# A change to a kernel

A Trainium2 kernel in raw Bass. Each change is traced through the code before it is run; then its result is given, and at the end why.

## The inputs

From the reference program:

~~~python
D_MODEL = 1024
BATCH = 1
SEQ = 256
DEPTH = 2
MLA_HEADS = 8
QK_NOPE = 64
QK_ROPE = 32
V_HEAD = 64
Q_LORA = 256
KV_LORA = 256
ROPE_THETA = 10000.0
ATTN_BLOCK = 128
SC_GROUPS = 8
SC_WIDTH = 512
SC_K = 3
CF_GROUPS = 8
CF_WIDTH = 512
CF_K = 31
GM_GROUPS = 4
GM_WIDTH = 512
GM_CHUNK = 128
N_BRANCH = 4
FFN_HIDDEN = -(-8 * D_MODEL // (3 * 256)) * 256
N_IN = Q_LORA + KV_LORA + QK_ROPE + 3 * SC_WIDTH + 2 * CF_WIDTH + 2 * GM_WIDTH + N_BRANCH * D_MODEL
EPS = 1e-6
CHUNK = 64
N_MEM = 256
NORM_EPS = 1e-6
NEG_INF = -1e30
RWKV_HEADS = 8
RWKV_HEAD_DIM = 64
RWKV_DIM = RWKV_HEADS * RWKV_HEAD_DIM
RWKV_DECAY_RANK = 64
RWKV_A_RANK = 64
RWKV_V_RANK = 32
RWKV_GATE_RANK = 128
RWKV_LNX_EPS = 1e-5 * RWKV_HEAD_DIM
RWKV_SIZES = (RWKV_DIM, RWKV_DIM, RWKV_DIM, RWKV_DECAY_RANK, RWKV_A_RANK, RWKV_GATE_RANK)
RWKV_COLS = sum(RWKV_SIZES)
DSA_HEADS = 8
DSA_HEAD_DIM = 64
DSA_DIM = DSA_HEADS * DSA_HEAD_DIM
IDX_HEADS = 8
IDX_DIM = 64
DSA_TOPK_MAX = 256
Q_BLOCK = 128
def setup_inputs(seed=0):
    out = dict(first_inputs(seed))
    for name, value in second_inputs(seed + 1).items():
        if name != "x":
            out[name + "_2"] = value
    return out
def setup_inputs(seed=0):
    import zlib
    import numpy as np
    out = dict(_drawn_inputs(seed))
    spreads = {}
    factors = {'mla_q_norm': 7.928,
     'mla_kv_norm': 5.704,
     'cf_conv_b': 2.674,
     'cf_ln_b': 4.345,
     'gm_ln_b': 3.812,
     'gm_bs': 5.0,
     'gate_b': 4.464,
     'norm_mix_2': 5.937,
     'rwkv_w2_2': 25.582,
     'rwkv_a0_2': 8.0,
     'rwkv_v0_2': 3.642,
     'rwkv_kk_2': 64.0,
     'rwkv_ka_2': 8.0,
     'rwkv_lnx_g_2': 64.0,
     'rwkv_lnx_b_2': 64.0,
     'dsa_q_norm_2': 55.007,
     'dsa_k_norm_2': 58.519,
     'idx_k_norm_2': 50.946,
     'norm_mem_2': 34.821,
     'mem_tok_norm_2': 31.7,
     'mem_q_norm_2': 33.262,
     'mem_k_norm_2': 33.202,
     'norm_ffn_2': 37.293,
     'moe_bias_2': 58.528,
     'rwkv_w0_2': 3.644}
    for name, (base, spread) in spreads.items():
        noise = np.random.default_rng([zlib.crc32(name.encode()), seed]).standard_normal(out[name].shape)
        drawn = base * np.exp(spread * noise) if base else spread * noise
        out[name] = jnp.asarray(drawn.astype(out[name].dtype))
    for name, factor in factors.items():
        out[name] = (out[name] * factor).astype(out[name].dtype)
    return out
~~~

## The kernel

This version passes the check below. Parts that the changes do not touch are left out, as marked.

~~~python
import numpy as np
from contextlib import ExitStack
import concourse.bass as bass
from concourse import mybir
S = 256
F32 = mybir.dt.float32
F32R = mybir.dt.float32r
I32 = mybir.dt.int32
U32 = mybir.dt.uint32
ALU = mybir.AluOpType
ACT = mybir.ActivationFunctionType
AXX = mybir.AxisListType.X
MUL, ADD, SUB, MAX, MIN = ALU.mult, ALU.add, ALU.subtract, ALU.max, ALU.min
# ... lines 14 to 37 left out
class Ring:
    def __init__(self, views):
        self.views, self.now, self.i = views, [None] * len(views), 0
    def take(self):
        n = len(self.views)
        i = next(j % n for j in range(self.i, self.i + n) if self.now[j % n] is None or self.now[j % n].out != "held")
# ... lines 44 to 49 left out
    def next(self, name, inc=1):
        if name not in self.sem:
            self.sem[name] = self.ctx.enter_context(self.nc.semaphore(name))
            self.count[name] = 0
        self.count[name] += inc
        return self.sem[name], self.count[name]
# ... lines 56 to 58 left out
    def wait_ge(self, *signals):
        for sem, value in flat(signals):
            if self.seen.get(sem.name, 0) < value:
                self.e.wait_ge(sem, value)
                self.seen[sem.name] = value
    def tick(self, ins):
        ins.then_inc(self.own)
        self.n += 1
        return self.own, self.n
def flat(signals):
    r = []
    for s in signals:
        if isinstance(s, list):
            r += flat(s)
        elif s is not None:
# ... lines 74 to 121 left out
C2 = float(np.float32(np.round((TWO_PI - C1) * 2**20) / 2**20))
C3 = float(TWO_PI - C1 - C2)
MAGIC = 12582912.0
CDE = float(np.exp(-0.5) / 2)
GELU = float(np.sqrt(2 / np.pi))
def build(nc, ctx, ins, out):
    P = Signals(nc, ctx)
# ... lines 129 to 144 left out
    RS = sb("RS", 4 * 48)
# ... lines 146 to 177 left out
    def big(off, *shape, dt=F32):
        n = int(np.prod(shape))
        assert off + n <= ARENA, (off, shape)
        placed[0] += 1
        v = nc.alloc_sbuf_tensor_at(f"b{placed[0]}_{off}", [128, n], dt, offset=arena_at + 4 * off)[:, :]
        if len(shape) == 1:
            return v
        if len(shape) == 2:
            return v.rearrange("p (a b) -> p a b", b=shape[1])
        if len(shape) == 3:
            return v.rearrange("p (a b c) -> p a b c", b=shape[1], c=shape[2])
        return v.rearrange("p (a b c d) -> p a b c d", b=shape[1], c=shape[2], d=shape[3])
    def big2(off, *shape):
        n = int(np.prod(shape))
        return [big(off, *shape, dt=F32R), big(off + n, *shape, dt=F32R)]
    def bc(ap, n):
        return ap.unsqueeze(1).broadcast_to([ap.shape[0], n, ap.shape[-1]])
# ... lines 195 to 197 left out
        st = Step(kind)
# ... lines 199 to 202 left out
        b.ps = b.v
# ... lines 204 to 234 left out
    def unit_of(src, m, n, rows=None):
        u = Step("unit")
        u.i = len(units)
        u.src, u.m, u.n, u.rows = src, m, n, rows
# ... lines 239 to 241 left out
        u.raw = P.next(f"w_raw{f}" if rows is None else f"w_rows{f}", 16)
# ... lines 243 to 260 left out
    def gemm(kind, banks, kt, rhs, rdy, fields, ending=False):
        wide = SLOT // (kt * 128) if kt <= 4 else 1
        for n, blocks in enumerate(banks):
# ... lines 264 to 269 left out
            for t, (arr, b) in enumerate(blocks):
                for k0, k1 in chunks(kt):
                    b0 = b - b % wide
                    key = (id(arr), b0, k0)
                    if held is None or held[0] != key:
# ... lines 275 to 284 left out
    def split(dst, src, rdy, fac=1.0):
        st = step("split")
        st.dst, st.src, st.rdy, st.fac = dst, src, rdy, fac
        st.hi, st.lo = P.next("sp_hi"), P.next("sp_lo")
# ... lines 289 to 291 left out
        o.src, o.nt, o.bk, o.wait, o.end = src, nt, a_bank(full=False), [], None
# ... lines 293 to 301 left out
        st = step("square")
        st.sc, st.src, st.t0, st.rdy = Scr.take(), o.src[:, t0:t0 + 2, :], t0, rdy
        st.done = P.next("square")
        o.wait.append(st)
        sums_pe(o, keep)
    def mean_rs(src, nt, scale, eps, rdy, final=1.0, o=None):
        if o is None:
# ... lines 309 to 315 left out
        st = mean(o, scale, eps, final)
        yield
        return spread(st)
    def mean(o, scale, eps, final=1.0):
        st = step("mean")
        st.o, st.scale, st.eps, st.final, st.sc = o, scale, eps, final, Scr.take()
        emptied(o.bk)
        st.rs = P.next("rs")
        return st
    def spread(mn):
        st = step("spread")
        st.bk, st.sc, st.rdy = a_bank(), mn.sc, mn.rs
        mn.sc.out = st.bk.full
        return st.bk
    def head_rs(kind, src, nt, scale, eps, rdy, fields, heads=2, floor=None):
        w = heads
        bk = a_bank(full=False)
# ... lines 333 to 339 left out
        hr = step("hrs")
        hr.bk, hr.sums, hr.sc, hr.n = bk, st.done, Scr.take(), nt * 2 * w
        hr.scale, hr.eps, hr.floor = scale, eps, floor
        emptied(bk)
        hr.rs = P.next("rs")
        yield
        done = []
        for t0 in range(0, nt, 2):
            st = step(kind)
            st.m, st.t0, st.w, st.bk, st.sc, st.rdy, st.src = min(2, nt - t0), t0, w, a_bank(), hr.sc, hr.rs, src
            fields(st)
            done.append(emptied(st.bk))
        hr.sc.out = st.bk.full
        return done
    def rmsnorm(src, nt, gkey, l, dst, rdy, war=None, o=None):
        bk = yield from mean_rs(src, nt, 1.0 / (128 * nt), 1e-6, rdy, o=o)
# ... lines 356 to 370 left out
    def next_head():
        stage_no[0] += 1
        if stage_no[0] < len(HEADS):
            off = HEADS[stage_no[0]][2]
            xg[0] = h2 if off is None else big2(off, 8, S)
# ... lines 376 to 380 left out
        st = step("x_parts")
        st.p, st.gains, st.rdy = p, [vec(key, l, 2 * p + u) for u in range(2)], x_ready[p]
        st.dst = [d[:, 2 * p:2 * p + 2, :] for d in xg[0]]
        st.hi, st.lo = [P.next("xp_hi") for _ in range(2)], [P.next("xp_lo") for _ in range(2)]
# ... lines 385 to 387 left out
    def x_low(xp):
        if xp is not None:
# ... lines 390 to 394 left out
    class Wide:
# ... lines 396 to 411 left out
        def take_out(self, fields, raw):
            then = []
            for n, (b, us, pieces) in enumerate(self.jobs):
# ... lines 415 to 417 left out
                if raw is not None:
# ... lines 419 to 421 left out
            while then:
                then = [g for g in [f() for f in then if f is not None] if g is not None]
    def raw_fields(st, raw):
        st.rsb = raw.rsb
# ... lines 426 to 428 left out
    def start(kind, banks, fields, parts):
# ... lines 430 to 441 left out
        raw.rhs, raw.rdy = kcols(xg[0]), dict(xg_rdy)
# ... lines 443 to 447 left out
        mn = mean(x_sums[0], 1.0 / 1024, 1e-6)
        w.part(parts[-1], 8)
        bk = spread(mn)
        st = step("rsb")
        st.bk, st.war = bk, list(rsb_read)
# ... lines 453 to 470 left out
    def normed_x(raw):
        toks, before = {}, None
# ... lines 473 to 475 left out
        for t in range(0, 8, 2):
# ... lines 477 to 481 left out
            if before is not None:
# ... lines 483 to 488 left out
    def residual_rms(m, rdy, fac, o):
        sums_pe(o)
        mn = mean(o, fac * fac / 1024, 1e-6, fac)
        bk = spread(mn)
# ... lines 493 to 516 left out
    def ld(queue, slot, dst, src, rdy=None):
        st = step("load")
        st.dst, st.src, st.rdy, st.queue = dst, src, rdy, queue
        st.done = P.next("ld_" + slot, 16)
        return st.done
    def take_up(dst, src, war=None):
# ... lines 523 to 525 left out
    def attention(nh, q, kk, scale, v, dst, dv, rdy, nks=(256, 256), pen=None):
        kept, turned, done = {}, {}, []
        for h in range(nh + 2):
            if h < nh:
                st = step("scores" if pen is None else "scores_pen")
                st.q, st.kk, st.nks, st.scale, st.rdy, st.pen = q(h), kk(h), nks, scale, rdy, pen
                st.bk, st.sc, st.st, st.su = a_bank(), Scr.take(), Stat.take(), Stat.take()
                st.p3 = pair(st.sc.v)
                if pen is None:
# ... lines 535 to 572 left out
        first.sc, first.sc2 = Scr.take(), Scr.take()
        first.pos, first.freq, first.ld = pos.partition_broadcast(128), freq, P.next("ld_pos", 16)
        done = []
# ... lines 576 to 587 left out
    def block1_mix(l):
# ... lines 589 to 607 left out
        zero = step("zeros")
# ... lines 609 to 735 left out
                    q_turn(qr.pop(0))
                yield
            st = step("values1")
            st.bks = [bank(Gb) for _ in range(2)]
            st.rhs, st.rdy, st.V, st.pieces = kcols([x[:, 2:4, :] for x in CP2]), ck, V, []
            for g in range(2):
                u = unit(w_ukv, 4 * g, 4, 0, 2)
                st.pieces.append([piece(u, 0, tb, 0, 2) for tb in range(2)])
            st.split_to = u.i + 1 + AHEAD
            for tb in range(2):
                st.bks[tb].full, st.bks[tb].at = st.pieces[1][tb].mark, st.bks[tb].i
                vd.append(emptied(st.bks[tb]))
            yield
        def rest():
            cd2 = []
            def to_cc(n, st):
                st.dst, st.src, st.war = ZS[:, 2 * n:2 * n + 2, 1:257], pair(st.bk.ps[:, :]), zero.zs
                cd2.append(emptied(st.bk))
            def to_x(n, st):
                st.z, st.c = ZS[:, 2 * n:2 * n + 2, 1:257], cd2[n]
                cd2[n] = emptied(st.bk)
            yield from paced(gemm("copy", pairs(wb, 4, 4), 8, rhs, hall, to_cc), W1R)
            yield from paced(gemm("times", pairs(wb, 8, 4), 8, rhs, hall, to_x), W1R)
            sd = []
            for t in range(4):
                st = step("short")
                st.t, st.l, st.sc, st.ZS, st.B, st.rdy, st.b = t, l, Scr.take(), ZS, Bc, list(cd2), list(bd)
                st.y = P.next("short_y")
                st.done = st.sc.out = P.next("short")
                sd.append(st.done)
            yield
            ud, vd = [], []
            def to_u(n, st):
                gelu_fields(st, 512, row(GU[:, 2 * n:2 * n + 2, :]), st.bk.ps[:, :])
                ud.append(st.done)
            yield from paced(gemm("gelu", pairs(wb, 20, 4), 8, rhs, hall, to_u), W1R)
            st = step("values2")
            st.bks = [bank(Gb) for _ in range(2)]
            st.rhs, st.rdy, st.pieces = rhs, hall, []
            st.k0s = range(0, 8, 2)
            for g in range(4):
                u = unit(ins["w_gv"][l], g, 1, 0, 8)
                st.pieces.append([piece(u, 0, tb, 0, 8) for tb in range(2)])
            st.split_to = u.i + 1 + AHEAD
            for tb in range(2):
                st.bks[tb].full, st.bks[tb].at = st.pieces[3][tb].mark, st.bks[tb].i
            vals = st
            for tb in range(2):
                st = step("gm_norm")
# ... lines 785 to 791 stand in the diff
            yield GW
            gd = []
            for g in range(4):
                st = step("gm_mix")
                st.g, st.bk, st.GV, st.WS, st.GR, st.GU, st.rdy, st.ws, st.gr, st.sc = g, a_bank(), GV, WS, GR, GU, vd, t_ws, t_gr, Scr.take()
                emptied(st.bk)
                st.u = ud
                st.done = st.sc.out = P.next("gm_mix")
                gd.append(st.done)
            yield
            late["s"] = split(BcS, Bc, sd)
            yield
            late["g"] = split(GUS, GU, gd)
            yield
        def gating():
            hb = step("half_bias")
            hb.sc, hb.l = Scr.take(), l
            hb.done = P.next("half_bias")
            gates = []
            yield from gemm("glu", pairs(wb, 16, 4), 8, rhs, hall, to_g)
            def to_gate(n, st):
                st.dst, st.hb, st.b = G[:, n:n + 1, :], hb.sc.v[:, n:n + 1], hb.done
                gates.append(emptied(st.bk))
            yield from gemm("gate1", [[(wb, b)] for b in range(28, 60)], 8, rhs, hall, to_gate)
            hb.sc.out = gates[-1]
            late["gates"] = gates
        weave([main(), rest(), conv()], WT1, gating(), FILL1)
        M = big(11264, 8, S)
        M2 = big2(13312, 8, S)
        mt = {}
        for b, (src, key, W) in enumerate(((BcS, "s", "w_o_sc"), (GUS, "g", "w_o_gm"), (CYS, "y", "w_o_cf"), (CP2, "o", "w_o_mla"))):
            gb = {"s": 1, "g": 3, "y": 2, "o": 0}[key]
            def to_m(n, st, b=b, gb=gb):
                st.b, st.M, st.G = b, row(M[:, 2 * n:2 * n + 2, :]), row(G[:, 8 * gb + 2 * n:8 * gb + 2 * n + 2, :])
                st.gates = [late["gates"], late["od"]]
                emptied(st.bk)
                if b == 0:
                    mt[n] = st.bk.out
                    return
                st.sc, st.m = Scr.take(), mt[n]
                st.done = st.sc.out = mt[n] = P.next("merge")
                if b == 3:
                    mt[n] = split([x[:, 2 * n:2 * n + 2, :] for x in M2], M[:, 2 * n:2 * n + 2, :], st.done)
            yield from gemm("merge", pairs(ins[W][l], 0, 8), 4, kcols(src), late[key], to_m)
        Y = big(0, 8, S)
        yd, ys = [], sums(Y, 8)
        gread = list(mt.values())
        yield from gemm_late("y_out", pairs(ins["w_out"][l], 0, 8), kcols(M2), {k: mt[k // 2] for k in range(8)}, y_out(Y, "npo", l, gread, ys, yd))
        residual_rms(Y, yd, 0.5, ys)
    def first_up(Wg, Wu, nt, F2, parts, side=None, read=None):
        fd, late = {}, []
        def to_f(j0):
            def f(n, st):
# ... lines 845 to 847 left out
                if read is not None:
# ... lines 849 to 860 left out
        beside = side(raw) if side is not None else iter(())
# ... lines 862 to 870 left out
    def ffn_up(Wg, Wu, nt, F2, hd, war, gate=None, rdy=None, j0=0):
        fd = {}
        def to_f(n, st):
# ... lines 874 to 877 left out
            if gate is not None:
# ... lines 879 to 902 left out
    after = []
# ... lines 904 to 916 left out
    def block2_mix(l):
# ... lines 918 to 920 left out
        CS = big(0, 15, S)
        CP = big(12032, 15, 257)
        zero = step("zero2")
        zero.CP, zero.rdy = CP, list(x_ready)
        zero.done = P.next("zero")
        md = []
        def mixed(st, t0, m, pp, srcs):
            st.CP, st.CS, st.t0, st.m, st.pp, st.srcs, st.l, st.zero = CP, CS, t0, m, pp, srcs, l, zero.done
# ... lines 929 to 1001 left out
        def rwkv():
# ... lines 1003 to 1028 left out
            kn = yield from head_rs("kk_norm", KK, 4, 1.0, 0.0, [st.done], kk_fields, floor=1e-24)
# ... lines 1030 to 1257 left out
        mt, done = {}, {}
# ... lines 1259 to 1286 left out
        def memory():
# ... lines 1288 to 1296 left out
            for t in range(0, 8, 2):
# ... lines 1298 to 1300 left out
                if first is not None:
# ... lines 1302 to 1310 left out
            yield from paced(gemm("copy", pairs(ins["mem_wkv_2"][l], 0, 4), 8, kcols(MH), dict(mh), to_k), W2K)
# ... lines 1312 to 1325 left out
        before = stage_end[0]
# ... lines 1327 to 1348 left out
        st = step("values3_out")
        st.bks, st.V, st.war = vals.bks, V, before
# ... lines 1351 to 1362 left out
    def block2_moe():
# ... lines 1364 to 1381 left out
        IDF, IDI = big(31344, 3, 35), big(31456, 3, 35, dt=I32)
# ... lines 1383 to 1475 left out
        def rows_unit(t, i, name, at, n):
            if t.rows is None:
# ... lines 1478 to 1590 left out
    def pe_program(e):
        E = Engine(e, own["pe"])
# ... lines 1593 to 1598 left out
        def turn(o, l):
            return e.transpose(o, l, IDENT[0:l.shape[0], 0:l.shape[0]])
        def gemm_step(st):
            E.wait_ge(st.bk.free)
            byk = isinstance(st.rdy, dict)
# ... lines 1604 to 1614 left out
        def wide(st):
            E.wait_ge(st.bk.free)
            for p in st.pieces:
                E.wait_ge(p.u.hi)
                E.wait_ge(p.u.lo)
                for k in range(st.k0, st.k1):
                    E.wait_ge(st.rdy[k])
                    c = slice(k * 128, (k + 1) * 128)
                    r = product(st.bk.ps[:, p.t * S:(p.t + 1) * S], (p.u.whi[:, c], p.u.wlo[:, c]), st.rhs(k), k + p.t == 0, k == 7 and p is st.pieces[-1])
# ... lines 1624 to 1987 left out
        table = dict(xt_turn=xt_turn, ranks=ranks, pick=pick, gather=gather, tile_gate=tile_up, tile_value=tile_up, tile_turn=tile_turn,
# ... lines 1989 to 1994 left out
        for st in steps:
            if st.kind in table:
                table[st.kind](st)
    def act_program(e):
        E = Engine(e, own["act"])
        made = [0]
        def high_parts(upto):
            for u in units[made[0]:upto]:
                E.wait_ge(u.raw)
                if u.split_after is not None:
# ... lines 2005 to 2007 left out
        def load(st):
# ... lines 2009 to 2011 left out
        def split_step(st):
            E.wait_ge(st.rdy)
            e.activation(st.dst[0], st.src, ACT.Copy, scale=st.fac).then_inc(st.hi[0])
# ... lines 2015 to 2018 left out
        def x_parts(st):
            E.wait_ge(st.rdy, t_vec)
            for u in range(2):
                e.activation(st.dst[0][:, u, :], x3[:, 2 * st.p + u, :], ACT.Copy, scale=st.gains[u]).then_inc(st.hi[u][0])
# ... lines 2023 to 2029 left out
        def y_out(st):
# ... lines 2031 to 2034 left out
            for u in range(2):
                ins = e.activation(st.dst[:, u, :], st.bk.ps[:, u * S:(u + 1) * S], ACT.Copy, scale=st.gains[u])
            ins.then_inc(st.bk.out[0])
        def up_gate(st):
            s = st.sc.v
            E.wait_ge(st.gp)
            e.activation(s[:, S:2 * S], s[:, 0:S], ACT.Tanh, scale=0.5).then_inc(st.th[0])
# ... lines 2042 to 2049 left out
        def glu(st):
            E.wait_ge(st.sc.free)
            E.wait_ge(st.bk.full)
            e.activation(st.sc.v, st.bk.ps[:, :], ACT.Tanh, scale=0.5).then_inc(st.bk.out[0])
# ... lines 2054 to 2065 left out
        def scores(st):
            E.wait_ge(st.max)
            E.wait_ge(st.sc.free, st.su.free)
            for b in range(2):
                ins = e.activation(st.p3[:, b, :], pair(st.bk.ps[:, :])[:, b, :], ACT.Exp, bias=st.st.v[:, 2 + b:3 + b],
                                   scale=float(st.scale), accum_out=st.su.v[:, b:b + 1])
# ... lines 2072 to 2088 left out
        def conv_z(st):
            E.wait_ge(st.sc.free)
            E.wait_ge(st.z)
            e.activation(pair(st.sc.v), st.CY[:, 2 * st.p:2 * st.p + 2, :], ACT.Tanh, scale=0.5).then_inc(st.th[0])
        def gelu(st):
# ... lines 2094 to 2098 left out
            e.activation(s, s, ACT.Tanh, scale=GELU).then_inc(st.th[0])
        def gate1(st):
            E.wait_ge(st.b)
            E.wait_ge(st.bk.full)
            e.activation(st.dst[:, 0, :], st.bk.ps[:, 0:S], ACT.Tanh, bias=st.hb, scale=0.5).then_inc(st.bk.out[0])
        def gate2(st):
            E.wait_ge(st.bk.full)
            e.activation(st.dst, st.bk.ps[:, 0:S], ACT.Tanh, scale=0.5).then_inc(st.bk.out[0])
        def up(st):
            E.wait_ge(st.sc.free)
            E.wait_ge(st.bk.full)
            e.activation(st.sc.v[:, 0:S], st.bk.ps[:, 0:S], ACT.Tanh, scale=0.5).then_inc(st.th[0])
        def rope_load(st):
            E.wait_ge(st.sc.free)
            e.dma_start(st.sc.v[:, 0:S].bitcast(I32), st.pos).then_inc(st.ld[0], 16)
# ... lines 2114 to 2122 left out
        def rw_low(st):
# ... lines 2124 to 2126 left out
            e.activation(st.tw.v[:, S:2 * S], st.CS[:, 14, :], ACT.Tanh, scale=0.5).then_inc(st.g0[0])
        def decay(st):
            hb, p = st.lo.hb.v, st.p
            for b, dst, o in ((st.bks[0], st.LW, 0), (st.bks[1], st.AA, 4)):
                E.wait_ge(st.lo.hbd, st.rdy)
                E.wait_ge(b.full)
                for u in range(2):
                    t = 2 * p + u
                    ins = e.activation(dst[:, t, :], b.ps[:, u * S:(u + 1) * S], ACT.Tanh, bias=hb[:, o + t:o + t + 1], scale=0.5)
# ... lines 2136 to 2142 left out
        def v_mix(st):
# ... lines 2144 to 2146 left out
            for u in range(2):
                t = 2 * st.p + u
                ins = e.activation(st.sc.v[:, u * S:(u + 1) * S], st.bk.ps[:, u * S:(u + 1) * S], ACT.Tanh, bias=st.hb.hb.v[:, 8 + t:9 + t], scale=0.5)
# ... lines 2150 to 2160 left out
        def rw_receptance(st):
            pr = st.pr
            E.wait_ge(pr.a2)
            e.activation(pr.LW[:, :, :], pr.CUM[:, :, :], ACT.Exp, scale=-1.0).then_inc(pr.e3x[0])
# ... lines 2165 to 2213 left out
        def index(st):
            s3 = st.sc.v[:, 0:2 * st.nk].rearrange("p (e s) -> p e s", e=2)
            E.wait_ge(st.sc.free)
            for h, b in enumerate(st.bks):
                E.wait_ge(b.full)
                e.activation(s3[:, h, :], b.ps[:, 0:st.nk], ACT.Relu, scale=0.125).then_inc(b.out[0])
# ... lines 2220 to 2233 left out
        def pick(st):
            E.wait_ge(st.war)
            E.wait_ge(st.bk.full)
            e.activation(st.t.SELT, st.bk.ps[:, 0:S], ACT.Copy)
            e.activation(st.t.GC, st.bk.ps[:, S:S + 1], ACT.Copy, scale=0.5).then_inc(st.bk.out[0])
        def gather(st):
            if st.z == 0:
                E.wait_ge(st.war)
                E.wait_ge(st.bk.full)
                e.activation(row(st.t.XG[0][:, 4 * st.c:4 * st.c + 4, :]), st.bk.ps[:, :], ACT.Copy).then_inc(st.bk.out[0])
        def tile_gate(st):
            E.wait_ge(st.sc.free)
            E.wait_ge(st.bk.full)
            e.activation(st.sc.v[:, 0:st.w], st.bk.ps[:, 0:st.w], ACT.Tanh, scale=0.5).then_inc(st.th[0])
        def tile_turn(st):
            E.wait_ge(st.war)
            E.wait_ge(st.bk.full)
            e.activation(row(st.FT[0]), st.bk.ps[:, 0:128 * st.n], ACT.Copy).then_inc(st.hi[0])
        def tile_down(st):
            E.wait_ge(st.war)
            for c, b in enumerate(st.bks):
                E.wait_ge(b.full)
                e.activation(st.DD[0][:, c * 512:(c + 1) * 512], b.ps[:, :], ACT.Copy).then_inc(st.hi[c][0])
        table = dict(xt_turn=xt_turn, pick=pick, gather=gather, tile_gate=tile_gate, tile_turn=tile_turn, tile_down=tile_down,
                     load=load, split=split_step, square=square, x_parts=x_parts, rsb=rsb, v_first=v_first, y_out=y_out, y_out_w=y_out, up_gate=up_gate, up_gate_w=up_gate, hsums=hsums, copy=copy, glu=glu, q=q, values1=values1, values3_out=values3_out,
                     scores=scores, scores_pen=scores_pen, att_turn=att_turn, conv_z=conv_z, gelu=gelu, gm_norm=gelu, gate1=gate1,
                     gate2=gate2, up=up, rope_load=rope_load, rope_table=rope_table, shift=shift, rw_low=rw_low, decay=decay, v_low=v_low, v_mix=v_mix,
                     rw_decay=rw_decay, rw_new_key=rw_new_key, rw_receptance=rw_receptance, rw_keys=rw_keys, g_turn=g_turn, g_w=g_w,
                     g_double=g_double, g_merge_z=g_merge_z, g_solve=g_solve, g_out=g_out, g_state=g_state, keys2=keys2, keys2_turn=keys2_turn,
                     index=index, route=route, gate_row=gate_row)
        for st in steps:
            if st.kind in HAS_UNITS:
                high_parts(st.split_to)
            if st.kind in table:
                table[st.kind](st)
    def dve_program(e):
        E = Engine(e, own["dve"])
        made = [0]
        rs_end = [None]
        def low_parts(upto):
            for u in units[made[0]:upto]:
                E.wait_ge(u.hi)
                if u.split_after is not None:
                    E.wait_ge(u.split_after.free)
                e.tensor_tensor(u.wlo, u.buf, u.whi.bitcast(F32), SUB).then_inc(u.lo[0])
            made[0] = max(made[0], min(upto, len(units)))
        def tt(o, a, b, op):
            return e.tensor_tensor(o, a, b, op)
        def ts(o, a, s1, s2, op0, op1=None):
            if s2 is None:
                return e.tensor_scalar(o, a, s1, None, op0)
# ... lines 2285 to 2318 stand in the diff
            if st.fac == 1.0:
                tt(st.dst[1], st.src, st.dst[0].bitcast(F32), SUB).then_inc(st.lo[0])
            else:
                stt(st.dst[1], st.src, st.fac, st.dst[0].bitcast(F32), MUL, SUB).then_inc(st.lo[0])
        def mean(st):
# ... lines 2324 to 2334 stand in the diff
            E.wait_ge(st.bk.full)
            E.wait_ge(st.sc.free)
            for u in range(2):
                ins = stt(s3[:, u, :], st.src[:, st.t + u, :], st.gains[u], st.bk.ps[:, 0:S], MUL, MUL)
            ins.then_inc(st.done[0])
        def x_low(st):
            xp = st.xp
            for u in range(2):
                E.wait_ge(xp.hi[u])
                stt(xp.dst[1][:, u, :], x3[:, 2 * xp.p + u, :], xp.gains[u], xp.dst[0][:, u, :].bitcast(F32), MUL, SUB).then_inc(xp.lo[u][0])
        def scaled_rsb(st):
            s3 = pair(st.sc.v)
            E.wait_ge(st.rdy, t_vec)
            E.wait_ge(st.sc.free)
            for u in range(2):
                ins = stt(s3[:, u, :], x3[:, st.t + u, :], st.gains[u], RSB[:, :], MUL, MUL)
            ins.then_inc(st.done[0])
        def copy_rs(st):
            E.wait_ge(st.rsb, st.war)
            E.wait_ge(st.bk.full)
            tt(st.dst, pair(st.bk.ps[:, :]), bc(RSB[:, :], 2), MUL).then_inc(st.bk.out[0])
        def shift_rs(st):
            E.wait_ge(st.rsb, st.zero)
            E.wait_ge(st.bk.full)
            for i, (dst, src) in enumerate(st.srcs):
                r = RSB[64 * i:64 * i + st.pp, :]
                ins = tt(dst, src, bc(r, 2) if len(src.shape) == 3 else r, MUL)
            ins.then_inc(st.bk.out[0])
            shift(st)
        def up_gate(st):
            E.wait_ge(st.rsb, st.sc.free)
            E.wait_ge(st.bk.full)
            tt(st.sc.v[:, 0:S], st.bk.ps[:, 0:S], RSB[:, :], MUL).then_inc(st.gp[0])
        def up_rs(st):
            st = st.a
            s, ps = st.sc.v, st.bk.ps
            E.wait_ge(st.gp, st.th)
            E.wait_ge(E.tick(stt(s[:, S:2 * S], s[:, S:2 * S], 1.0, s[:, 0:S], ADD, MUL)))
            stt(s[:, 0:S], ps[:, S:2 * S], 0.5, s[:, S:2 * S], MUL, MUL).then_inc(st.bk.out[0])
            E.wait_ge(st.bk.out)
            tt(s[:, 0:S], s[:, 0:S], RSB[:, :], MUL).then_inc(st.done[0])
        def residual(st):
            E.wait_ge(st.rdy, st.sc.free)
            E.wait_ge(st.bk.full)
            tt(pair(st.sc.v), st.m, bc(st.bk.ps[:, 0:S], 2), MUL).then_inc(st.scaled[0])
            E.wait_ge(st.scaled)
            x = x3[:, 2 * st.p:2 * st.p + 2, :]
            tt(x, x, pair(st.sc.v), ADD).then_inc(st.done[0])
        def kr_rope(st):
# ... lines 2384 to 2396 left out
        def conv(st):
# ... lines 2398 to 2400 left out
            for t in range(4):
# ... lines 2402 to 2405 left out
                ins = stt(CY[:, t, :], CA[:, t, k:k + S], vec("cfw", l, 4 * k + t), CY[:, t, :], MUL, ADD)
# ... lines 2407 to 2418 left out
        def conv_z(st):
            p, CY = st.p, st.CY
            E.wait_ge(st.bk.full)
            for t in (2 * p, 2 * p + 1):
                ins = stt(CY[:, t, :], CY[:, t, :], vec("clg", st.l, t), st.bk.ps[:, 0:S], MUL, MUL)
# ... lines 2424 to 2432 left out
        def conv_y(st):
            z = st.a.CY[:, 2 * st.a.p:2 * st.a.p + 2, :]
            E.wait_ge(st.a.z, st.a.th)
            stt(z, pair(st.a.sc.v), 1.0, z, ADD, MUL).then_inc(st.done[0])
# ... lines 2437 to 2445 left out
        def scores(st):
# ... lines 2447 to 2450 left out
            ts(s[:, 2:4], s[:, 0:2], -float(st.scale), None, MUL).then_inc(st.max[0])
# ... lines 2452 to 2456 left out
        def scores_pen(st):
            s, su, p3, nks = st.st.v, st.su.v, st.p3, st.nks
            E.wait_ge(st.rdy, st.sc.free)
            E.wait_ge(st.bk.full)
            a = [None, None]
            for b in range(2):
                ins = stt(p3[:, b, 0:nks[b]], pair(st.bk.ps[:, :])[:, b, 0:nks[b]], float(st.scale), st.pen(b), MUL, ADD)
                if b:
                    ins.then_inc(st.bk.out[0])
                    a[b] = st.bk.out
                else:
                    a[b] = E.tick(ins)
            E.wait_ge(st.st.free)
            for b in range(2):
                E.wait_ge(a[b])
                m = E.tick(e.reduce_max(s[:, b:b + 1], p3[:, b, 0:nks[b]], AXX))
            E.wait_ge(m)
            ts(s[:, 2:4], s[:, 0:2], -1.0, None, MUL).then_inc(st.max[0])
            E.wait_ge(st.exp)
            E.wait_ge(E.tick(e.reciprocal(su[:, 2:4], su[:, 0:2])))
            for b in range(2):
                ins = ts(p3[:, b, 0:nks[b]], p3[:, b, 0:nks[b]], su[:, 2 + b:3 + b], None, MUL)
            ins.then_inc(st.p[0])
        def att_out(st):
            E.wait_ge(st.bk.full)
            e.tensor_copy(st.dst, st.bk.ps[0:st.dv, 0:S]).then_inc(st.bk.out[0])
        def times(st):
            E.wait_ge(st.c)
            E.wait_ge(st.bk.full)
            tt(st.z, pair(st.bk.ps[:, :]), st.z, MUL).then_inc(st.bk.out[0])
        def short(st):
            y, t, l = st.sc.v[:, 0:S], st.t, st.l
            E.wait_ge(st.sc.free)
            E.wait_ge(st.rdy)
            E.wait_ge(E.tick(ts(y, st.ZS[:, t, 0:S], vec("scw", l, t), None, MUL)))
            E.wait_ge(E.tick(stt(y, st.ZS[:, t, 1:257], vec("scw", l, 4 + t), y, MUL, ADD)))
            stt(y, st.ZS[:, t, 2:258], vec("scw", l, 8 + t), y, MUL, ADD).then_inc(st.y[0])
            E.wait_ge(st.y, st.b)
            tt(st.B[:, t, :], st.B[:, t, :], y, MUL).then_inc(st.done[0])
        def gelu(st):
            s = st.sc.v[:, 0:st.w]
            E.wait_ge(st.sq)
            E.wait_ge(E.tick(ts(s, s, 0.044715, 1.0, MUL, ADD)))
            tt(s, s, st.src, MUL).then_inc(st.in_[0])
            E.wait_ge(st.th)
            stt(st.dst, s, 1.0, st.src, ADD, MUL).then_inc(st.bk.out[0])
        def gm_norm(st):
            gelu(st)
            gv, s, a, b = st.GV, st.sc2.v, st.s1.v, st.s2.v
            E.wait_ge(st.done)
# ... lines 2507 to 2513 stand in the diff
            tt(gv, gv, st.GR[:, 512:1024], ADD).then_inc(st.norm[0])
        def gm_mix(st):
            E.wait_ge(st.sc.free, st.gr)
            E.wait_ge(st.bk.full)
            o = 1024 + st.g * 128
            tt(st.sc.v[:, 0:S].rearrange("p (n t) -> p n t", n=2), st.bk.ps[:, 0:S].rearrange("p (n t) -> p n t", n=2),
               bc(st.GR[:, o:o + 128], 2), ADD).then_inc(st.bk.out[0])
            E.wait_ge(st.bk.out, st.u)
            stt(st.GU[:, st.g, :], st.GU[:, st.g, :], 0.5, st.sc.v[:, 0:S], MUL, MUL).then_inc(st.done[0])
        def half_bias(st):
            E.wait_ge(st.sc.free, t_vec)
            ts(st.sc.v[:, 0:32], vec("gb", st.l, 0, 32), 0.5, None, MUL).then_inc(st.done[0])
        def merge(st):
            E.wait_ge(st.gates)
            if st.b == 0:
                E.wait_ge(st.bk.full)
                stt(st.M, st.G, 1.0, st.bk.ps[:, :], ADD, MUL).then_inc(st.bk.out[0])
                return
            E.wait_ge(st.sc.free)
            E.wait_ge(st.bk.full)
            stt(st.sc.v, st.G, 1.0, st.bk.ps[:, :], ADD, MUL).then_inc(st.bk.out[0])
            E.wait_ge(st.bk.out, st.m)
            tt(st.M, st.M, st.sc.v, ADD).then_inc(st.done[0])
        def up(st):
            s, ps = st.sc.v, st.bk.ps
            E.wait_ge(st.th)
            E.wait_ge(E.tick(stt(s[:, S:2 * S], s[:, 0:S], 1.0, ps[:, 0:S], ADD, MUL)))
            stt(s[:, 0:S], ps[:, S:2 * S], 0.5, s[:, S:2 * S], MUL, MUL).then_inc(st.bk.out[0])
            if st.gate is not None:
                E.wait_ge(st.bk.out, st.g)
                tt(s[:, 0:S], s[:, 0:S], st.gate, MUL).then_inc(st.gated[0])
        def add_x_step(st):
            E.wait_ge(st.before)
            E.wait_ge(st.bk.full)
            if st.fac == 1.0 and st.plain:
                tt(st.x, st.bk.ps[:, :], st.x, ADD).then_inc(st.bk.out[0])
            else:
                stt(st.x, st.bk.ps[:, :], st.fac, st.x, MUL, ADD).then_inc(st.bk.out[0])
        def add_x0(st):
            E.wait_ge(st.gb, st.sc.free)
            E.wait_ge(st.bk.full)
            tt(pair(st.sc.v), pair(st.bk.ps[:, :]), bc(st.gate, 2), MUL).then_inc(st.bk.out[0])
            E.wait_ge(st.bk.out, st.before)
            tt(st.x, st.sc.v, st.x, ADD).then_inc(st.done[0])
        def rope_table(st):
            ang, kx, o = st.a.sc.v[:, 256:512], st.a.sc2.v[:, 0:S], st.o
            shift_, add = ((0.25, np.pi / 2), (0.0, 0.0))[st.j]
            if st.j == 0:
                E.wait_ge(st.a.sc2.free, t_vec)
                E.wait_ge(st.a.ld)
                E.wait_ge(E.tick(ts(ang, st.a.sc.v[:, 0:S].bitcast(I32), st.a.freq, None, MUL)))
            E.wait_ge(E.tick(ts(kx, ang, float(1 / TWO_PI), float(shift_), MUL, ADD)))
            E.wait_ge(E.tick(ts(kx, kx, MAGIC, None, ADD)))
            E.wait_ge(E.tick(ts(kx, kx, -MAGIC, None, ADD)))
            E.wait_ge(E.tick(stt(o, kx, -C1, ang, MUL, ADD)))
            E.wait_ge(E.tick(stt(o, kx, -C2, o, MUL, ADD)))
            E.wait_ge(E.tick(stt(o, kx, -C3, o, MUL, ADD)))
            E.wait_ge(E.tick(ts(o, o, float(add), None, ADD)))
            ts(o, o, 3.1415925, -3.1415925, MIN, MAX).then_inc(st.ang[0])
        def shift(st):
            CP, CS, t0, m, pp = st.CP, st.CS, st.t0, st.m, st.pp
            E.wait_ge(st.bk.out)
            E.wait_ge(st.zero)
            a = E.tick(tt(CS[0:pp, t0:t0 + m, :], CP[0:pp, t0:t0 + m, 0:S], CP[0:pp, t0:t0 + m, 1:257], SUB))
            E.wait_ge(a)
            for t in range(t0, t0 + m):
                ins = stt(CS[0:pp, t, :], CS[0:pp, t, :], vec("mu", st.l, t)[0:pp, :], CP[0:pp, t, 1:257], MUL, ADD)
# ... lines 2581 to 2624 left out
        def gain_norm(st):
            E.wait_ge(st.bk.full)
            ps3 = pair(st.bk.ps[:, 0:st.m * S])
            for u in range(st.m):
                ins = stt(st.src[:, st.t0 + u, :], st.src[:, st.t0 + u, :], st.gains[u], ps3[:, u, :], MUL, MUL)
# ... lines 2630 to 2633 left out
        def rw_decay(st):
# ... lines 2635 to 2641 left out
            stt(pr.AR[:, :, :, 0, :], pr.KK[:, :, :].rearrange(by128, s=128), -1.0, pr.LW[:, :, :].rearrange(by128, s=128), MUL, MUL).then_inc(pr.a1[0])
# ... lines 2643 to 2662 left out
        def rw_keys_end(st):
# ... lines 2664 to 2668 left out
            for t in range(4):
                ins = stt(pr.BB[:, t, :], pr.r3[:, t, :], vec("rk", pr.l, t), pr.k3[:, t, :], MUL, MUL)
# ... lines 2671 to 2677 left out
        def heads(ps, n=8):
# ... lines 2679 to 2741 left out
        def y_center(st):
            yp = row(st.Y[:, 2 * st.p:2 * st.p + 2, :])
            E.wait_ge(st.bk.full)
            stt(yp, st.bk.ps[:, :], -1.0 / 64, yp, MUL, ADD).then_inc(st.bk.out[0])
        def y_gate(st):
            E.wait_ge(st.rdy, t_vec)
            for t in range(4):
                stt(st.Y[:, t, :], st.Y[:, t, :], vec("lxg", st.l, t), st.BB[:, t, :], MUL, ADD).then_inc(st.aff[t][0])
            for t in range(4):
                E.wait_ge(st.aff[t])
                ins = stt(st.Y[:, t, :], st.Y[:, t, :], vec("lxb", st.l, t), st.GG[:, t, :], ADD, MUL)
# ... lines 2753 to 2760 left out
        def index(st):
# ... lines 2762 to 2764 left out
            for h in range(2):
# ... lines 2766 to 2770 left out
                else:
                    E.wait_ge((E.own, E.n))
                    ins = stt(sco, s3[:, h, :], w, sco, MUL, ADD)
# ... lines 2774 to 2778 left out
        def index_mask(st):
            sco = st.SCO[:, st.b0:st.b0 + st.nk]
            E.wait_ge(E.tick(ts(sco, sco, float(8 ** -0.5), None, MUL)))
# ... lines 2782 to 2843 left out
        def tile_gate(st):
            v = st.sc.v[:, 0:st.w]
            E.wait_ge(st.th)
            stt(v, v, 1.0, st.bk.ps[:, 0:st.w], ADD, MUL).then_inc(st.bk.out[0])
        def tile_value(st):
            E.wait_ge(st.a.bk.out, st.t.sides, st.war)
            E.wait_ge(st.bk.full)
            stt(st.FF, st.bk.ps[:, 0:st.w], st.t.GC, st.a.sc.v[:, 0:st.w], MUL, MUL).then_inc(st.bk.out[0])
        def tile_turn(st):
            E.wait_ge(st.hi)
            tt(row(st.FT[1]), st.bk.ps[:, 0:128 * st.n], row(st.FT[0]).bitcast(F32), SUB).then_inc(st.bk.out[0])
        def tile_down(st):
            for c, b in enumerate(st.bks):
                E.wait_ge(st.hi[c])
                tt(st.DD[1][:, c * 512:(c + 1) * 512], b.ps[:, :], st.DD[0][:, c * 512:(c + 1) * 512].bitcast(F32), SUB).then_inc(b.out[0])
        def over(st):
            E.wait_ge(st.rdy)
            E.wait_ge(E.tick(ts(st.OV, st.RK[:, 17:24], 128.5, None, ALU.is_gt)))
            E.wait_ge(E.tick(e.tensor_tensor_scan(st.ORD, ONES[:, 0:7], st.OV, 0.0, MUL, ADD)))
            for j in range(3):
                n = E.tick(stt(st.PICK[:, j, :], st.ORD, float(j + 1), st.OV, ALU.is_equal, MUL))
            E.wait_ge(n)
            E.wait_ge(E.tick(tt(st.TMP, st.PICK, bc(IOTA8[:, 0:7], 3), MUL)))
            E.wait_ge(E.tick(e.reduce_sum(st.EJ[:, 0, :], st.TMP, AXX)))
            for i, rows in ((1, 1024.0), (2, 1408.0), (0, 2048.0)):
                n = E.tick(ts(st.EJ[:, i, :], st.EJ[:, 0, :], rows, None, MUL))
                if i == 2:
                    E.wait_ge(n)
            E.wait_ge(n)
            for j in range(3):
                for i, c0, c1 in ((0, 0, 16), (1, 16, 24), (2, 24, 35)):
                    n = E.tick(ts(st.IDF[:, j, c0:c1], st.ROWS[:, 0:c1 - c0], st.EJ[:, i, j:j + 1], None, ADD))
            E.wait_ge(n)
            e.tensor_copy(st.IDI.rearrange("p j n -> p (j n)"), st.IDF.rearrange("p j n -> p (j n)")).then_inc(st.done[0])
        def over_tokens(st):
            j, sel = st.j, bc(st.PICK[:, st.j, :], 2)
            E.wait_ge(st.rdy)
            for src, dst in ((st.GT, st.OVG), (st.MASK, st.OVM), (st.RK[:, 0:16].rearrange("p (b n) -> p b n", b=2), st.OVR)):
                E.wait_ge(E.tick(tt(st.TMP, src[:, :, 1:8], sel, MUL)))
                n = E.tick(e.reduce_sum(dst[:, j, :], st.TMP, AXX))
                E.wait_ge(n)
            ts(st.OVR[:, j, :], st.OVR[:, j, :], -128.0, None, ADD).then_inc(st.done[0])
        table = dict(xt_turn=xt_turn, ranks=ranks, choose=choose, gather=gather, tile_gate=tile_gate, tile_value=tile_value, tile_turn=tile_turn,
                     tile_down=tile_down, scatter=add_x_step, over=over, over_tokens=over_tokens,
                     split=split_step, x_low=x_low, scaled_rsb=scaled_rsb, copy_rs=copy_rs, copy_rs_w=copy_rs, shift_rs=shift_rs, shift_rs_w=shift_rs,
                     up_gate=up_gate, up_gate_w=up_gate, up_rs=up_rs,
                     mean=mean, hrs=hrs, scaled=scaled, residual=residual, kr_rope=kr_rope, glu=glu, conv=conv,
                     conv_mean=conv_mean, conv_z=conv_z, conv_y=conv_y, q_turn=q_turn, scores=scores, scores_pen=scores_pen, att_out=att_out, times=times,
                     short=short, gelu=gelu, gm_norm=gm_norm, gm_mix=gm_mix, half_bias=half_bias, merge=merge, up=up, add_x=add_x_step, add_x_w=add_x_step,
                     add_x0=add_x0, rope_table=rope_table, shift=shift, rw_low=rw_low, decay=decay, cumsum=cumsum, v_low=v_low, v_mix=v_mix,
                     kk=kk, kk_norm=head_scaled, y_norm=head_scaled, gain_norm=gain_norm, rw_decay=rw_decay, rw_new_key=rw_new_key,
                     rw_receptance=rw_receptance, rw_keys=rw_keys, rw_keys_end=rw_keys_end, rw_bonus=rw_bonus, g_product=g_product, g_low=g_low,
                     g_diag=g_diag, g_double=g_double, g_merge=g_merge, g_state=g_state, g_out=g_out, state=state, y_state=y_state, y_center=y_center,
                     y_gate=y_gate, rope2=rope2, index=index, index_mask=index_mask, top8=top8, penalty=penalty, route=route, gate_diag=gate_diag)
        for st in steps:
            if st.kind in HAS_UNITS:
                low_parts(st.split_to)
            if st.kind in table:
# ... lines 2902 to 2907 stand in the diff
            e.memset(st.ZS[:, :, :], 0.0).then_inc(st.zs[0])
        def zero2(st):
            E.wait_ge(st.rdy)
            e.memset(st.CP[:, :, 0:1], 0.0).then_inc(st.done[0])
        def load(st):
# ... lines 2913 to 2919 stand in the diff
        for u in units:
            if u.rows is not None:
                E.wait_ge(u.raw_after.hi)
                E.wait_ge(u.raw_after.lo)
                E.wait_ge(u.rows[1])
                e.indirect_dma_start(u.buf, None, u.src, bass.IndirectOffsetOnAxis(ap=u.rows[0], axis=0)).then_inc(u.raw[0], 16)
    def sp_program(e):
        E = Engine(e, own["sp"])
        e.dma_start(VEC[:, :], ins["vecs"]).then_inc(t_vec[0], 16)
        for i in range(4):
            e.dma_start(X[:, i * 512:(i + 1) * 512], ins["xT"][:, i * 512:(i + 1) * 512]).then_inc(t_x[i][0], 16)
        for u in units:
            if u.i == 2:
                e.dma_start(CST[:, :], ins["cst"]).then_inc(t_cst[0], 16)
            if u.rows is not None:
                continue
            if u.raw_after is not None:
                E.wait_ge(u.raw_after.hi)
                E.wait_ge(u.raw_after.lo)
            e.dma_start(u.buf.rearrange("p (m n) -> p m n", n=u.n), u.src).then_inc(u.raw[0], 16)
        for i in range(4):
            E.wait_ge(x_ready[i])
            e.dma_start(out[:, i * 512:(i + 1) * 512], X[:, i * 512:(i + 1) * 512]).then_inc(t_out[i][0], 16)
        for i in range(4):
            E.wait_ge(t_out[i])
    HAS_UNITS = {"tile_gate", "tile_value", "tile_down", "first_units", "wide", "copy_rs", "up_gate", "shift_rs", "y_out", "copy", "glu", "times", "gelu", "gate1", "gate2", "merge", "up", "add_x", "add_x0", "shift", "q", "values1", "values2",
                 "values3", "keys2"}
    with nc.Block() as block:
        @block.tensor
        def _(e):
            pe_program(e)
        @block.scalar
        def _(e):
            act_program(e)
        @block.vector
        def _(e):
            dve_program(e)
        @block.gpsimd
        def _(e):
            pool_program(e)
        @block.sync
        def _(e):
            sp_program(e)
def constants():
    c = np.zeros((128, NCST), np.float32)
    i = np.arange(128)
    c[:, 0:128] = np.eye(128)
    c[:, 128:256] = 1.0
    c[:, 256:384] = (i[:, None] // 64) == (i[None, :] // 64)
# ... lines 2969 to 2994 left out
def pack_vectors(inputs):
    cols = []
    for l in range(2):
        for key, name, n in VECS1 + VECS2:
# ... lines 2999 to 3006 left out
            if key == "mu":
                z = np.zeros(64, a.dtype)
# ... lines 3009 to 3018 left out
def blocks(a):
    lead, (k, n) = a.shape[:-2], a.shape[-2:]
# ... lines 3021 to 3023 left out
def row_pairs(a):
    l, k, n = a.shape
    return np.ascontiguousarray(a.reshape(l, k // 256, 2, 128, n).transpose(0, 1, 3, 2, 4)).reshape(l, k // 256, 128, 2 * n)
def padded(a, left, width):
    r = np.zeros((*a.shape[:-1], width), a.dtype)
    r[..., left:left + a.shape[-1]] = a
# ... lines 3030 to 3068 left out
def kernel(**inputs):
# ... lines 3070 to 3073 left out
    ins = {k: nc.dram_tensor("in_" + k, a.shape, mybir.dt.from_np(a.dtype), kind="ExternalInput").ap() for k, a in arrays.items()}
# ... lines 3075 to 3079 left out
~~~

## The check

Each version is built for the chip and then run in the instruction-level simulator with its race detector on. The run must end, and the outputs must be finite and agree with the reference within bounds. A version can fail by a data race, a semaphore race, a deadlock, NaN or inf, wrong values, a read of memory that it has not written, or a refusal by the build. The simulator fills memory that was never written with NaN and refuses most reads of bytes that still belong to an earlier tile.

## Change 1, to the kernel above

~~~diff
--- before.py
+++ after.py
@@ -785,7 +785,7 @@
                 st.bk, st.GV, st.GR, st.gr = vals.bks[tb], GV[:, tb, :], GR, t_gr
                 gelu_fields(st, 512, GV[:, tb, :], st.bk.ps[:, :])
                 st.s1, st.s2, st.sc2 = Stat.take(), Stat.take(), Scr.take()
-                st.norm = P.next("gm_norm")
+                st.mean, st.root, st.norm = P.next("gm_mean"), P.next("gm_root"), P.next("gm_norm")
                 st.sc2.out = st.s1.out = st.s2.out = st.norm
                 vd.append(st.norm)
                 yield
@@ -2285,34 +2285,15 @@
             return e.tensor_scalar(o, a, s1, s2, op0, op1)
         def stt(o, a, s, b, op0, op1):
             return e.scalar_tensor_tensor(out=o, in0=a, scalar=s, in1=b, op0=op0, op1=op1)
-        def rsqrt(dst, src, scale, eps, w, done, final=1.0, floor=None, out=None):
-            pp = src.shape[0]
-            v, t, y = RS[0:pp, 0:w], RS[0:pp, 48:48 + w], RS[0:pp, 96:96 + w]
-            by = float((1024 / 27 / final) ** 2)
+        def scaled_mean(src, scale, eps, w, done, root, final=1.0, floor=None):
+            v = RS[0:src.shape[0], 0:w]
+            by = float(1 / final ** 2)
             E.wait_ge(rs_end[0])
             if floor is None:
-                ins = ts(v, src, float(scale * by), float(eps * by), MUL, ADD)
+                ts(v, src, float(scale * by), float(eps * by), MUL, ADD).then_inc(done[0])
             else:
-                ins = ts(v, src, float(floor), by, MAX, MUL)
-            if out is not None:
-                ins.then_inc(out[0])
-                E.wait_ge(out)
-            else:
-                E.wait_ge(E.tick(ins))
-            E.wait_ge(E.tick(ts(y.bitcast(I32), v.bitcast(I32), -0.5, float(0x5f3759df), MUL, ADD)))
-            E.wait_ge(E.tick(tt(t, y, y, MUL)))
-            E.wait_ge(E.tick(tt(t, t, v, MUL)))
-            E.wait_ge(E.tick(stt(t, t, -10 / 3, t, ADD, MUL)))
-            E.wait_ge(E.tick(stt(y, t, 5.0, y, ADD, MUL)))
-            E.wait_ge(E.tick(stt(t, y, -1.0, y, MUL, MUL)))
-            E.wait_ge(E.tick(tt(t, t, v, MUL)))
-            ins = stt(dst, t, 64 / 3, y, ADD, MUL)
-            if done is None:
-                done = E.tick(ins)
-            else:
-                ins.then_inc(done[0])
-            rs_end[0] = done
-            return done
+                ts(v, src, float(floor), by, MAX, MUL).then_inc(done[0])
+            rs_end[0] = root
         def split_step(st):
             E.wait_ge(st.rdy)
             E.wait_ge(st.hi)
@@ -2324,11 +2305,11 @@
             o = st.o
             E.wait_ge(st.sc.free)
             E.wait_ge(o.end)
-            rsqrt(st.sc.v[:, 2:4], o.bk.ps[:, 0:2], st.scale, st.eps, 2, st.rs, final=st.final, out=o.bk.out)
+            scaled_mean(o.bk.ps[:, 0:2], st.scale, st.eps, 2, o.bk.out, st.rs, final=st.final)
         def hrs(st):
             E.wait_ge(st.sc.free)
             E.wait_ge(st.sums)
-            rsqrt(st.sc.v[:, 0:st.n], st.bk.ps[:, 0:st.n], st.scale, st.eps, st.n, st.rs, floor=st.floor, out=st.bk.out)
+            scaled_mean(st.bk.ps[:, 0:st.n], st.scale, st.eps, st.n, st.bk.out, st.rs, floor=st.floor)
         def scaled(st):
             s3 = pair(st.sc.v)
             E.wait_ge(st.rdy, t_vec)
@@ -2507,7 +2488,8 @@
             E.wait_ge(st.sc2.free, st.s1.free, st.s2.free)
             E.wait_ge(E.tick(e.bn_stats(s[:, 0:6], gv)))
             E.wait_ge(E.tick(e.bn_aggr(a[:, 0:2], s[:, 0:6])))
-            E.wait_ge(rsqrt(b[:, 0:1], a[:, 1:2], 1.0, 4e-6, 1, None))
+            scaled_mean(a[:, 1:2], 1.0, 4e-6, 1, st.mean, st.root)
+            E.wait_ge(st.root)
             E.wait_ge(E.tick(ts(gv, gv, a[:, 0:1], b[:, 0:1], SUB, MUL)))
             E.wait_ge(st.gr)
             E.wait_ge(E.tick(tt(gv, gv, st.GR[:, 0:512], MUL)))
@@ -2902,6 +2884,16 @@
                 table[st.kind](st)
     def pool_program(e):
         E = Engine(e, own["pool"])
+        E.wait_ge(E.tick(e.memset(RS[:, 144:192], -0.5)))
+        def mean(st):
+            E.wait_ge(st.o.bk.out)
+            e.tensor_tensor(st.sc.v[:, 2:4], RS[:, 0:2], RS[:, 144:146], ALU.pow).then_inc(st.rs[0])
+        def hrs(st):
+            E.wait_ge(st.bk.out)
+            e.tensor_tensor(st.sc.v[:, 0:st.n], RS[:, 0:st.n], RS[:, 144:144 + st.n], ALU.pow).then_inc(st.rs[0])
+        def gm_norm(st):
+            E.wait_ge(st.mean)
+            e.tensor_tensor(st.s2.v[:, 0:1], RS[:, 0:1], RS[:, 144:145], ALU.pow).then_inc(st.root[0])
         def zeros(st):
             E.wait_ge(st.rdy)
             e.memset(st.CA[:, :, :], 0.0).then_inc(st.ca[0])
@@ -2913,7 +2905,7 @@
             if st.queue == "pool":
                 E.wait_ge(st.rdy)
                 e.dma_start(st.dst, st.src).then_inc(st.done[0], 16)
-        table = dict(zeros=zeros, zero2=zero2, load=load)
+        table = dict(zeros=zeros, zero2=zero2, load=load, mean=mean, hrs=hrs, gm_norm=gm_norm)
         for st in steps:
             if st.kind in table:
                 table[st.kind](st)
~~~

### Trace

1. The diff, hunk by hunk.
 - Step gm_norm gains two semaphores, "gm_mean" and "gm_root".
 - The `rsqrt` helper on VectorE becomes `scaled_mean`, one instruction into `RS[:, 0:w]`. It takes a `done` and a `root` signal.
 - `mean` and `hrs` call it with the bank's `out` as `done` and `st.rs` as `root`.
 - `gm_norm` calls it with `st.mean` and `st.root`, then waits for `st.root`.
 - The GpSimd program writes -0.5 to `RS[:, 144:192]` and gains `mean`, `hrs` and `gm_norm`, each one `ALU.pow` into the statistic's buffer.
 - The GpSimd table gains the three names.

2. Is the arithmetic equal? With an exact guess, the old chain has q = y*y*v = 1. Then `(q - 10/3)*q` is -7/3, and adding 5 gives 8/3 times y. The next product is -64/9, and 64/3 - 64/9 = 128/9. So the result is 128/9 * 8/3 = 1024/27 times v^-0.5. The old `by` was (1024/27/final)^2, so the outcome was final/sqrt(mean). The new `by` is 1/final^2, and `(x*by)^-0.5` is final/sqrt(x). Both branches agree: `scale*by` and `eps*by` on one, `MAX, MUL` with `floor, by` on the other. Equal up to the old polynomial's error.

3. Can the power overflow or meet a zero? The floor branch for kk_norm passes `floor=1e-24`, whose power is 1e12, finite in fp32. An all-zero row in a head norm with eps takes eps, and gm_norm adds 4e-6. No zero or negative base comes from these forms, since the sources are sums of squares or a variance.

4. Who writes the exponents, and when? `E.wait_ge(E.tick(e.memset(RS[:, 144:192], -0.5)))` is first on the GpSimd queue, and the wait follows it. The Trainium skill's GPSIMD page says that consecutive Pool instructions are no barrier between cores; here the wait supplies the order, and each core reads its own partitions anyway. `RS = sb("RS", 4 * 48)` has 192 columns, so 144:192 fits. Old v, t and y ended at 144, and the new v uses 0:w. The exponent slice `144:144 + st.n` fits for n up to 48, the same room that v had.

5. Are the operands legal? The GpSimd instructions read RS and write `st.sc.v` or `st.s2.v`, all SBUF. The PSUM source `o.bk.ps[:, 0:2]` or `st.bk.ps` is read only by VectorE's `ts`, so the rule that GpSimd cannot touch PSUM is kept. Widths match: 2, 2, 2 in mean; n, n, n in hrs; 1, 1, 1 in gm_norm. The Trainium skill does not say whether `pow` is among the ALU operations of a GpSimd tensor_tensor; this stays a residual risk for the build.

6. RS columns 0:w: can the next `scaled_mean` overwrite them before GpSimd has read them? First trip: `rs_end[0]` is None, and `flat` drops None, so there is no wait. VectorE writes RS and increments `done`. GpSimd waits for `st.o.bk.out`, reads RS and increments `st.rs`. Second trip: `E.wait_ge(rs_end[0])` waits for that `rs` value, which the power raises on completion. If the trip after a gm_norm is a mean, the value is gm_root instead, already reached by VectorE's own wait. The write after read is closed on each trip.

7. Destination buffers: GpSimd does not wait for `st.sc.free`. VectorE does, in `E.wait_ge(st.sc.free)`, before its `ts`; that instruction raises `bk.out`, and GpSimd's write follows it. So the release of the old holder is ordered through VectorE. For gm_norm, VectorE waits for `st.s2.free` before bn_stats, and `st.mean` follows. The readers wait for `mn.rs` or `hr.rs` through `st.rdy`, or for `st.root` before `ts(gv, gv, a[:, 0:1], b[:, 0:1], ...)`. No reader shown leans on VectorE's own order.

8. Removed waits: the old code waited for `out` on VectorE after its first instruction, because v was read next on that engine. VectorE reads v no more, so that wait is not missed. In gm_norm, bn_aggr's tick is waited for before `scaled_mean` reads `a[:, 1:2]`.

9. Semaphore counts. "rs" was raised once per mean or hrs by VectorE, and is now raised once per step by GpSimd. `P.next("rs")` is called when the step is made, and GpSimd walks the same `steps`, so value k belongs to power k. Successive raises are separated, because power k+1 needs VectorE's write, which waited for root k. "gm_mean" and "gm_root" go up once per gm_norm: two per block 1 mix, values 1, 2 and then 3, 4 for a second layer. `done[0]` receives one increment. The bank's `out` still gets one per use, from VectorE. Two more semaphores are allocated; the total cannot be counted from the printed lines.

10. Does GpSimd's one queue close a cycle? It now mixes powers with `zeros`, `zero2`, `load`, and the indirect DMAs after the loop. All engines walk `steps` in one order. A power waits for VectorE's part of the same step; VectorE waits for powers of earlier steps, or, in gm_norm, its own. `zero2` waits for `list(x_ready)`, copied from signals already made at that point, hence from earlier steps. The `rdy` of pool loads and of `zeros` is in lines left out; likely they too point backwards.

11. The indirect DMAs are the sharper question. They follow every power on the queue, so a power that needs a row unit's result would hang. Row units appear in `rows_unit` inside block2_moe, which takes no layer argument, and they wait for `u.rows[1]`, made by the over step. A later block2_mix would have put a `zero2` ahead of these DMAs while waiting for the MoE's x, which would have hung the passing version too; so the MoE stands after the last mix. The norms of its input come before routing. A mean after the expert tiles is not shown: the tail steps are scatter and the output DMA of `X`. No cycle is found, though part of block2_moe is left out.

12. gm_norm inside one step: VectorE finishes `gelu(st)` with `bk.out`, waits for `st.done`, runs the statistics and raises `st.mean`; GpSimd then raises `st.root`. ACT's part, `gelu`, needs neither. Earlier GpSimd entries depend on earlier steps only, so VectorE's pause ends.

13. Weighing. No fault was found in values, hazards or counts. What remains: legality of `pow` on GpSimd, the semaphore total, and left-out rdy lists. The riskiest new access is GpSimd reading `RS[:, 0:w]` while VectorE reuses it; `E.wait_ge(rs_end[0])` with `rs_end[0] = root` closes it. The forecast is that this version passes.

Verdict before the run: it passes the check (chance of passing: 83 in 100).

### Result

The version passed the check. It also gave the right result on a Trainium2 chip.

## Why change 1 passed

A near version failed with a data race:

~~~text
RaceCondition: Single-core race (core 0)
READ(RS) without proper synchronization with prior op WRITE(RS) which is Pool instruction #5, but this READ is only synchronized with Pool instructions through #4.
Prior Instruction I-34958 :  PL Memset out=[dt.float32@RS_set+144:[[192, 128], [1, 48]]] mode=Const constant=3204448256 
Current Instruction I-34966 :  PL TensorTensor wait:S[ps4_out]>=1 out=[dt.float32@SC_set+2:[[3072, 128], [1, 2]]] in=[dt.float32@RS_set:[[192, 128], [1, 2]], dt.float32@RS_set+144:[[192, 128], [1, 2]]] op=AluOpType.pow  update:S[rs]++1
~~~

From that version to this one:

~~~diff
--- before.py
+++ after.py
@@ -2885,5 +2885,5 @@
     def pool_program(e):
         E = Engine(e, own["pool"])
-        e.memset(RS[:, 144:192], -0.5)
+        E.wait_ge(E.tick(e.memset(RS[:, 144:192], -0.5)))
         def mean(st):
             E.wait_ge(st.o.bk.out)
~~~

The change moves the last step of every reciprocal root to the Pool queue, where each `ALU.pow` reads two parts of RS: the mean in `RS[:, 0:w]` and the exponents in `RS[:, 144:192]`. The exponents are the easiest place to break, because the memset that writes them and the powers that read them share a queue, and the powers wait only for VectorE's signal. `E.wait_ge(E.tick(e.memset(RS[:, 144:192], -0.5)))` keeps this right: the queue waits for the memset's completion before any power.

The near version has the bare `e.memset(RS[:, 144:192], -0.5)`. Its message names that memset (constant 3204448256, the bits of -0.5) as the prior write and a `pow` TensorTensor as the read, whose only wait is `S[ps4_out]>=1`. That signal comes from VectorE and says nothing about the memset. The rule comes from the message: a Pool read needs a wait on the earlier Pool write's completion, or an explicit drain between them. The GPSIMD page gives the chip's form of it, for a read of partitions that a different core wrote.

The mean columns are kept by `rs_end[0] = root` with `E.wait_ge(rs_end[0])`: VectorE rewrites them only after the power that read them.

The trace in hindsight. The forecast was right. Step 4 decided the exponents, step 6 the reuse of the mean columns.

Step 4 adds that "each core reads its own partitions anyway". That is true of these operands, but it would not have spared the version without the wait: the simulator reported that race. The step did rest its order on the wait.

One sentence is false, without effect on the verdict: step 10 says that all engines walk `steps`, but `sp_program` walks `units`; only the other four programs loop over `steps`. The sums hold. Recounted: 128/9 times 8/3 is 1024/27, and 144 + 48 is 192.

Steps 10 and 11 rested on left-out lines for the `rdy` lists and the order of block2_moe. The result settles those, the doubt in step 5 whether `pow` is allowed on Pool, and the semaphore total in step 9.

To carry over. When a change adds a constant that a Pool memset writes and later Pool instructions read, check that a wait on the memset's completion or an explicit drain stands between them; a wait on another engine's signal does not cover it, unless a wait that covers the memset lies behind that signal.
